# A change to a kernel

A Trainium2 kernel in Tile. Each change is traced through the code before it is run; then its result is given, and at the end why.

## The inputs

From the reference program:

~~~python
D_MODEL = 1024
BATCH = 1
SEQ = 512
DEPTH = 1
D_CONV = D_MODEL // 2
CONV_WIDTH = 31
M_INNER = D_MODEL // 2
M_HEADS = 4
M_HEAD_DIM = M_INNER // M_HEADS
QK_CONV_WIDTH = 4
CHUNK = 64
N_GROUPS = 4
E_PER_GROUP = 8
N_EXPERTS = N_GROUPS * E_PER_GROUP
TOP_K = 2
D_EXPERT = D_MODEL // 2
EXPERT_ROWS = 128
RMS_EPS = 1e-6
LN_EPS = 1e-5
IN_WIDTHS = (D_CONV, D_CONV, M_INNER, M_INNER, M_INNER, M_INNER, M_HEADS, M_HEADS, D_MODEL, D_MODEL)
D_IN = 2 * D_CONV + 4 * M_INNER + 2 * M_HEADS + 2 * D_MODEL
DEPTH_2 = 2
N_A_LAYERS = DEPTH_2 // 2
N_B_LAYERS = DEPTH_2 - N_A_LAYERS
A_HEADS = 8
A_DK = 128
A_DV = 128
A_CONV = 4
A_CHUNK = 64
A_QK = A_HEADS * A_DK
A_V = A_HEADS * A_DV
A_IN = 2 * A_QK + 2 * A_V + 2 * A_HEADS
B_HEADS = 16
B_KV_HEADS = 4
B_GROUP = B_HEADS // B_KV_HEADS
B_DH = 64
B_WINDOW = 128
B_BLOCK = 128
FFN_DIM = 2816
FFN_CONV = 3
EPS = 1e-6
_drawn_inputs = setup_inputs
def setup_inputs(seed=0):
    out = dict(first_inputs(seed))
    for name, value in second_inputs(seed + 1).items():
        if name != "x":
            out[name + "_2"] = value
    return out
def setup_inputs(seed=0):
    import zlib
    import numpy as np
    out = dict(_drawn_inputs(seed))
    spreads = {}
    factors = {'g_norm1': 6.671,
     'conv_dw_b': 5.256,
     'conv_ln_g': 8.0,
     'conv_ln_b': 6.669,
     'qk_conv_b': 7.338,
     'm_norm_g': 8.0,
     'g_norm2': 3.239,
     'b_rg': 8.0,
     'b_re': 8.0,
     'kv_norm_2': 3.631,
     'kv_b_2': 3.668,
     'b_norm_2': 6.147,
     'b_b_q_2': 8.0,
     'b_b_o_2': 9.834,
     'f_conv_b_2': 2.992,
     'b_sinks_2': 7.7}
    for name, (base, spread) in spreads.items():
        noise = np.random.default_rng([zlib.crc32(name.encode()), seed]).standard_normal(out[name].shape)
        drawn = base * np.exp(spread * noise) if base else spread * noise
        out[name] = __import__('jax').numpy.asarray(drawn.astype(out[name].dtype))
    for name, factor in factors.items():
        out[name] = (out[name] * factor).astype(out[name].dtype)
    return out
~~~

## The kernel

This version passes the check below. Parts that the changes do not touch are left out, as marked.

~~~python
from contextlib import ExitStack
import numpy as np
import concourse.bass as bass
import concourse.tile as tile
from concourse import mybir
from concourse.masks import make_identity
F32 = mybir.dt.float32
F32R = mybir.dt.float32r
I32 = mybir.dt.int32
U8 = mybir.dt.uint8
ACTF = mybir.ActivationFunctionType
ALU = mybir.AluOpType
AX = mybir.AxisListType
PSUM = bass.MemoryType.PSUM
DRAM = bass.MemoryType.DRAM
T = 512
NT = 4
D = 1024
KD = 8
EPS = 1e-6
class Net:
    def __init__(self, ctx, tc, a):
        self.ctx, self.tc, self.nc, self.a = ctx, tc, tc.nc, a
        self.pools = {}
        self.n = 0
    def pool(self, name, bufs=1, space=None, ctx=None):
        kw = {} if space is None else {"space": space}
        p = (ctx or self.ctx).enter_context(self.tc.tile_pool(name=name, bufs=bufs, **kw))
        self.pools[name] = p
        return p
    def tl(self, pool, tag, shape, dt=F32, bufs=None):
        self.n += 1
        kw = {} if bufs is None else {"bufs": bufs}
        return self.pools[pool].tile(shape, dt, tag=tag, name=f"{tag}_{self.n}", **kw)
    def act(self, dt=F32, shape=(128, T)):
        return self.tl("act", "act", list(shape), dt)
    def small(self, shape, dt=F32, tag="small"):
        n = 1
        for x in shape[1:]:
            n *= x
        if n >= 64:
            return self.act(dt, shape)
        return self.tl("small", f"{tag}{shape[1:]}{dt}", list(shape), dt)
    def const(self, name, shape, dt=F32):
        return self.pools["cst"].tile(list(shape), dt, name=name, tag=name)
    def setup(self, raw=5, w=3, res=10):
# ... lines 47 to 61 left out
        nc.vector.tensor_copy(out=z[32:40], in_=self.ident[32:40, 32:40])
        nc.scalar.copy(out=self.pick, in_=z)
    def res(self):
        return self.tl("res", "res", [128, T])
    def mm_ps(self):
        return self.tl("ps", "mm", [128, T], F32, bufs=3)
    def wk_ps(self):
        return self.tl("ps", "wk", [128, T], F32, bufs=self.n_wk)
    def raw(self, src, n):
        t = self.tl("raw", "raw", [128, 2048])
        self.nc.sync.dma_start(out=t[:, :n], in_=src)
        return t
    def split_w(self, src, n):
        hi = self.tl("w", "whi", [128, 1024], F32R)
        lo = self.tl("w", "wlo", [128, 1024], F32R)
        self.split(hi[:, :n], lo[:, :n], src)
        return hi, lo
    def split(self, hi, lo, src):
        self.nc.scalar.copy(out=hi, in_=src)
        self.nc.vector.tensor_tensor(out=lo, in0=src, in1=hi.bitcast(F32), op=ALU.subtract)
    def split_act(self, src, scale=None):
        hi, lo = self.act(F32R), self.act(F32R)
        if scale is None:
            self.split(hi, lo, src)
        else:
            self.nc.scalar.activation(out=hi, in_=src, func=ACTF.Copy, scale=scale)
            self.nc.vector.scalar_tensor_tensor(
                out=lo, in0=src, scalar=scale, in1=hi.bitcast(F32), op0=ALU.mult, op1=ALU.subtract)
        return hi, lo
    def dense(self, p, w, x, first=True, last=True, off=0):
        for _ in self.dense_steps(p, w, x, first, last, off):
            pass
    def dense_steps(self, p, w, x, first=True, last=True, off=0):
        wh, wl = w
        n = len(x)
        mm = self.nc.tensor.matmul
        for k, (xh, xl) in enumerate(x):
            s = slice(off + k * 128, off + (k + 1) * 128)
            mm(out=p, lhsT=wh[:, s], rhs=xh, start=first and k == 0, stop=False)
            yield
            mm(out=p, lhsT=wh[:, s], rhs=xl, start=False, stop=False)
            yield
            mm(out=p, lhsT=wl[:, s], rhs=xh, start=False, stop=last and k == n - 1)
            yield
    def rsqrt_cols(self, x, n, scale, eps):
        y = self.small([128, n], tag="rsqrt")
        for _ in self.rsqrt_steps(y, x, n, scale, eps):
            pass
        return y
# ... lines 111 to 131 left out
    def colsums(self, p, src, first=True, last=True, c0=0):
        for i in range(NT):
            self.nc.tensor.matmul(out=p[:, c0 + i:c0 + i + 1], lhsT=src[:, i * 128:(i + 1) * 128], rhs=self.ones,
                                  start=first and i == 0, stop=last and i == NT - 1)
    def sumsq(self, p, hs, gain=None, c0=0, first=True, last=True, direct=False):
        nc = self.nc
        acc = None
        for k, h in enumerate(hs):
            sq = self.act()
            nc.scalar.activation(out=sq, in_=h, func=ACTF.Square, scale=1.0 if gain is None else gain[:, k:k + 1])
            if direct:
                self.colsums(p, sq, first and k == 0, last and k == len(hs) - 1, c0)
            elif k == 0:
                acc = sq
            elif k < len(hs) - 1:
                nc.vector.tensor_tensor(out=acc, in0=acc, in1=sq, op=ALU.add)
            else:
                self.colsums(p, acc, first, False, c0)
                self.colsums(p, sq, False, last, c0)
    def bcast_cols(self, r):
        p = self.wk_ps()
        for i in range(NT):
            self.nc.tensor.matmul(out=p[:, i * 128:(i + 1) * 128], lhsT=r[:, i:i + 1].to_broadcast([128, 128]),
                                  rhs=self.ident, start=True, stop=True)
        return p
    def bcast_sb(self, r):
        pb = self.bcast_cols(r)
        rb = self.act()
        self.nc.scalar.copy(out=rb, in_=pb)
        return rb
    def rms(self, hs, eps=EPS, direct=False):
        p = self.wk_ps()
        self.sumsq(p, hs, direct=direct)
        r = self.rsqrt_cols(p[:, :NT], NT, 1.0 / D, eps)
        return r, self.bcast_sb(r)
    def narrow(self, src, n, x):
# ... lines 168 to 173 left out
        p = self.mm_ps()
        for k, (xh, xl) in enumerate(x):
            mm(out=p[:2 * n], lhsT=wc[:, k], rhs=xh, start=k == 0, stop=False)
            mm(out=p[:n], lhsT=wc[:, k, :n], rhs=xl, start=False, stop=k == KD - 1)
        t, f = self.act(), self.small([128, n])
        nc.scalar.copy(out=t[:2 * n], in_=p[:2 * n])
        nc.vector.tensor_tensor(out=f[:2 * n], in0=self.ident[:2 * n, :n], in1=self.ident[:2 * n, n:2 * n], op=ALU.add)
        o = self.wk_ps()
# ... lines 182 to 197 left out
    def ffn(self, hs, gain, w_up, taps, bias, w_down):
        nc = self.nc
        x = [self.split_act(hs[k], gain[:, k:k + 1]) for k in range(KD)]
        _, rb = self.rms(hs)
        NP = 22
        for half in range(2):
            av = []
            for i in range(half * 11, half * 11 + 11):
# ... lines 206 to 218 left out
                nc.vector.tensor_tensor(out=u, in0=g, in1=ys[1], op=ALU.mult)
                av.append(self.split_act(u))
            new = []
            for m in range(KD):
# ... lines 223 to 227 left out
                h = self.res()
                nc.vector.tensor_tensor(out=h, in0=p, in1=hs[m], op=ALU.add)
                new.append(h)
            hs = new
        return hs
def merge(*gens, fill=None):
    lists = [(g, n) for g, n in gens if g is not None]
    m = len(lists)
    if fill is not None:
        lists.append(fill)
    done = [0] * len(lists)
    alive = [True] * len(lists)
# ... lines 240 to 246 left out
class Delta:
    def delta_consts(self):
        nc = self.nc
        t, c, x, lo, up = (self.act(I32, (128, 128)) for _ in range(5))
        nc.gpsimd.iota(t, pattern=[[0, 128]], base=0, channel_multiplier=1)
        nc.gpsimd.iota(c, pattern=[[1, 128]], base=0, channel_multiplier=0)
        nc.vector.tensor_tensor(out=x, in0=t, in1=c, op=ALU.bitwise_xor)
        nc.vector.tensor_tensor(out=lo, in0=t, in1=c, op=ALU.is_gt)
        nc.vector.tensor_tensor(out=up, in0=c, in1=t, op=ALU.is_gt)
        self.masks = self.const("masks", [128, 14, 64], U8)
        for l in range(7):
            y = self.act(I32, (128, 128))
            nc.vector.tensor_scalar(out=y, in0=x, scalar1=l, scalar2=None, op0=ALU.logical_shift_right)
            for j, m in enumerate((lo, up)):
                b = lambda t: t.rearrange("p (g e c) -> p g e c", e=2, c=1 << l)[:, :, j, :]
                nc.vector.scalar_tensor_tensor(out=self.masks[:, 2 * l + j].rearrange("p (g c) -> p g c", c=1 << l),
                                               in0=b(y), scalar=1.0, in1=b(m), op0=ALU.is_equal, op1=ALU.mult)
    def rows(self, name, p, n):
        nc = self.nc
        t = self.pools["act"].tile([40, T], F32R, tag=name, name=name, bufs=1)
        nc.gpsimd.memset(t.bitcast(F32), 0.0)
        nc.scalar.copy(out=t[0:n], in_=p[0:n])
        nc.vector.tensor_tensor(out=t[32:32 + n], in0=p[0:n], in1=t[0:n].bitcast(F32), op=ALU.subtract)
        return t
    def row_bcast(self, p, rows, h):
        self.nc.tensor.matmul(out=p, lhsT=self.pick[:, h:h + 1].to_broadcast([40, 128]), rhs=rows, start=True, stop=True)
    def delta(self, x2, gf, x, sums, w_gate16, w_head, taps, dtB, alogB, onorm, w_out):
# ... lines 274 to 286 left out
        G = {}
# ... lines 288 to 312 left out
        d = self.small([128, NT, 8])
        nc.vector.tensor_tensor(out=d, in0=G["gl"], in1=G["gc"], op=ALU.subtract)
        nc.scalar.activation(out=G["egc"], in_=G["gc"], func=ACTF.Exp)
        nc.scalar.activation(out=G["egl"], in_=G["gl"], func=ACTF.Exp)
# ... lines 317 to 321 left out
        on = []
        fill = self.dl_gates(w_head, ot, on)
        pre = lambda h: self.dl_pre(st[h], h)
        merge((qkv(1), 3), (pre(0), 2))
        for s in range(9):
            merge((qkv(s + 2) if s < 6 else None, 3), (pre(s + 1) if s < 7 else None, 2),
                  (self.dl_inv(st[s]) if s < 8 else None, 8), (self.dl_scan(st[s - 1], s - 1, ot) if s else None, 5),
                  fill=(fill, 4) if s > 5 else None)
        new = []
        todo = []
        def finish():
            k, p, wp = todo.pop(0)
            self.dense(p, wp, on[7:], first=False, off=7 * 128)
            t, h = self.act(), self.res()
            nc.vector.scalar_tensor_tensor(out=t, in0=x2[k], scalar=gf[:, k:k + 1], in1=rb1, op0=ALU.mult, op1=ALU.mult)
            nc.vector.tensor_tensor(out=h, in0=p, in1=t, op=ALU.add)
            new.append(h)
        while len(on) < 7:
            next(fill)
        for k in range(KD):
            if k % 2 == 0:
# ... lines 343 to 346 left out
            if k == 2:
                for _ in fill:
                    pass
            if k > 1:
# ... lines 351 to 381 left out
    def dl_tile(self, w):
        nc = self.nc
        wp = self.split_w(w, 1024)
        p = self.mm_ps()
        self.dense(p, wp, self.dl_x)
        z = self.act()
        nc.vector.tensor_tensor(out=z, in0=p, in1=self.dl_rb, op=ALU.mult)
        return z
    def dl_proj(self, s, h, w_head, raws):
        nc = self.nc
        w = self.raw(w_head(h), 2048)
        for t, n in enumerate("qkv"):
            if n == "v":
                if h % 2 == 0:
# ... lines 396 to 406 left out
    def dl_gates(self, w_head, ot, on):
        nc = self.nc
        for h in range(8):
# ... lines 410 to 417 left out
            for n in range(NT):
                c = slice(n * 128, n * 128 + 128)
                nc.tensor.transpose(out=pt[:, c], in_=ot[h][:, c], identity=self.ident)
            o = self.act()
            nc.vector.scalar_tensor_tensor(out=o, in0=pt, scalar=self.dl_on, in1=g, op0=ALU.mult, op1=ALU.mult)
            on.append(self.split_act(o))
            yield
    def dl_pre(self, s, h):
# ... lines 426 to 430 left out
        p = self.wk_ps()
        for j, t in enumerate((s["q"], s["k"])):
            sq = self.act()
            nc.scalar.activation(out=sq, in_=t, func=ACTF.Square)
# ... lines 435 to 455 left out
        kT = self.act()
        nc.scalar.copy(out=kT, in_=pk2)
        yield
        pb = self.wk_ps()
        self.row_bcast(pb, self.gc_rows, h)
        dt = self.act()
        for n in range(NT):
            nc.vector.tensor_scalar(out=bl(dt, n), in0=bl(pb, n), scalar1=G["gc"][:, n, h:h + 1], scalar2=0.0,
                                    op0=ALU.subtract, op1=ALU.min)
        nc.scalar.activation(out=dt, in_=dt, func=ACTF.Exp)
        DT = self.act()
        nc.gpsimd.affine_select(out=b3(DT), in_=b3(dt), pattern=[[0, NT], [1, 128]], compare_op=ALU.is_ge, fill=0.0,
                                base=0, channel_multiplier=-1)
        eg = self.act()
# ... lines 470 to 472 left out
        s["qd"] = qd
        pv = self.wk_ps()
        for n in range(NT):
            nc.tensor.transpose(out=bl(pv, n), in_=bl(s["v"], n), identity=self.ident)
        vt = self.act()
        nc.scalar.copy(out=vt, in_=pv)
        s["vt"] = vt
        pG = self.wk_ps()
        for n in range(NT):
            mm(out=bl(pG, n), lhsT=bl(kT, n), rhs=bl(kT, n), start=True, stop=True)
        NTt = self.act()
        for n in range(NT):
            nc.vector.scalar_tensor_tensor(out=bl(NTt, n), in0=bl(pG, n), scalar=G["nbeta"][:, n, h:h + 1],
                                           in1=bl(DT, n), op0=ALU.mult, op1=ALU.mult)
        pA = self.wk_ps()
        for n in range(NT):
            mm(out=bl(pA, n), lhsT=bl(kT, n), rhs=bl(s["q"], n), start=True, stop=True)
        aT = self.act()
        nc.vector.tensor_tensor(out=aT, in0=pA, in1=DT, op=ALU.mult)
        s["aT"] = aT
        s["N"], s["kbe"] = NTt, kbe
        yield
    def dl_inv(self, s):
        nc = self.nc
        mm = nc.tensor.matmul
        b3 = lambda t: t.rearrange("p (n c) -> p n c", n=NT)
        bl = lambda t, n: t[:, n * 128:n * 128 + 128]
        NTt, kbe = s["N"], s["kbe"]
        Tm, Um, Y = self.act(), self.act(), self.act()
        for t in (Tm, Um):
            nc.gpsimd.tensor_copy(out=b3(t), in_=self.ident.unsqueeze(1).to_broadcast([128, NT, 128]))
        nc.gpsimd.memset(Y, 0.0)
        half = lambda t, l, j: t.rearrange("p (n g e c) -> p n g e c", n=NT, e=2, c=1 << l)[:, :, :, j, :]
        c4 = lambda p, l: p[:, :256].rearrange("p (n g c) -> p n g c", n=NT, c=1 << l)
        def put(t, l, j, p):
            m = self.masks[:, 2 * l + j].rearrange("p (g c) -> p g c", c=1 << l)
            nc.vector.copy_predicated(out=half(t, l, j), mask=m.unsqueeze(1).to_broadcast([128, NT, 64 >> l, 1 << l]),
                                      data=p)
        pY = self.wk_ps()
        for n in range(NT):
            nc.tensor.transpose(out=bl(pY, n), in_=bl(NTt, n), identity=self.ident)
        put(Tm, 0, 0, half(pY, 0, 0))
        put(Um, 0, 1, half(NTt, 0, 1))
        yield
        for l in range(1, 7):
            q = lambda p, n: p[:, n * 64:n * 64 + 64]
            pY = self.wk_ps()
            for n in range(NT):
                mm(out=q(pY, n), lhsT=bl(NTt, n), rhs=half(Tm, l, 0)[:, n], start=True, stop=True)
            nc.scalar.copy(out=half(Y, l, 0), in_=c4(pY, l))
            if l < 6:
                pT = self.wk_ps()
                for n in range(NT):
                    mm(out=q(pT, n), lhsT=bl(Um, n), rhs=half(Y, l, 0)[:, n], start=True, stop=True)
                put(Tm, l, 0, c4(pT, l))
                pU = self.wk_ps()
                for n in range(NT):
                    nc.tensor.transpose(out=bl(pU, n), in_=bl(Tm, n), identity=self.ident)
                put(Um, l, 1, half(pU, l, 1))
            else:
                pU = self.wk_ps()
                for n in range(NT):
                    mm(out=q(pU, n), lhsT=bl(Y, n), rhs=half(Um, l, 1)[:, n], start=True, stop=True)
                put(Um, l, 1, c4(pU, l))
            yield
        pc = self.wk_ps()
        for n in range(NT):
            mm(out=bl(pc, n), lhsT=bl(kbe, n), rhs=bl(Um, n), start=True, stop=True)
        kc = self.act()
        nc.scalar.copy(out=kc, in_=pc)
        s["kc"], s["U"] = kc, Um
        yield
    def dl_scan(self, s, h, ot):
        nc, G = self.nc, self.G
        mm = nc.tensor.matmul
        b3 = lambda t: t.rearrange("p (n c) -> p n c", n=NT)
        bl = lambda t, n: t[:, n * 128:n * 128 + 128]
        po = self.tl("ps", "po", [128, T], F32, bufs=1)
        S = None
        for n in range(NT):
            pv = self.wk_ps()
            mm(out=pv[:, :128], lhsT=bl(s["U"], n), rhs=bl(s["vt"], n), start=True, stop=n == 0)
            if n:
                mm(out=pv[:, :128], lhsT=bl(s["kc"], n), rhs=S, start=False, stop=True)
            vn = self.tl("small", "s128", [128, 128], F32, bufs=6)
            nc.vector.tensor_scalar(out=vn, in0=pv[:, :128], scalar1=G["beta"][:, n, h:h + 1], scalar2=None, op0=ALU.mult)
            if n:
                mm(out=bl(po, n), lhsT=bl(s["qd"], n), rhs=S, start=True, stop=False)
            mm(out=bl(po, n), lhsT=bl(s["aT"], n), rhs=vn, start=n == 0, stop=True)
            if n < NT - 1:
                pS = pv[:, 128:256]
                mm(out=pS, lhsT=bl(s["kd"], n), rhs=vn, start=True, stop=True)
                S2 = self.tl("small", "s128", [128, 128], F32, bufs=6)
                if n:
                    nc.vector.scalar_tensor_tensor(out=S2, in0=S, scalar=G["egl"][:, n, h:h + 1], in1=pS,
                                                   op0=ALU.mult, op1=ALU.add)
                else:
                    nc.vector.tensor_copy(out=S2, in_=pS)
                S = S2
            yield
        ss = self.small([128, NT])
        for n in range(NT):
            j = self.tl("small", "s128", [128, 128], F32, bufs=6)
            nc.scalar.activation(out=j, in_=bl(po, n), func=ACTF.Square, accum_out=ss[:, n:n + 1])
        t, t2 = self.small([128, NT]), self.small([128, NT])
        nc.vector.tensor_tensor(out=t, in0=ss, in1=s["rq"], op=ALU.mult)
        nc.vector.tensor_tensor(out=t2, in0=t, in1=s["rq"], op=ALU.mult)
        ro = self.rsqrt_cols(t2, NT, 1.0 / 128, EPS)
        f = self.small([128, NT])
        nc.vector.tensor_tensor(out=f, in0=ro, in1=s["rq"], op=ALU.mult)
        o = self.act()
        nc.vector.tensor_tensor(out=b3(o), in0=b3(po), in1=f.unsqueeze(2).to_broadcast([128, NT, 128]), op=ALU.mult)
        ot[h] = o
        yield
NB = 16
FILL = 12 * [(4, 4, 4)] + 3 * [(4, 4, 3)] + 4 * [(2, 2, 2)]
class Attn:
    def attn_consts(self):
        nc = self.nc
        d = self.const("distM", [128, 256])
        nc.gpsimd.iota(d, pattern=[[-1, 256]], base=128, channel_multiplier=1,
                       allow_small_or_imprecise_dtypes=True)
        nc.gpsimd.affine_select(out=d, in_=d, pattern=[[-1, 256]], compare_op=ALU.is_ge, fill=1e30,
                                base=128, channel_multiplier=1)
        nc.gpsimd.affine_select(out=d, in_=d, pattern=[[1, 256]], compare_op=ALU.is_ge, fill=1e30,
                                base=-1, channel_multiplier=-1)
        self.distM = d
        self.qscale = self.const("qscale", [128, KD])
        self.nslope = self.const("nslope", [128, 16])
        for h in range(16):
            slope = 2.0 ** (-(h + 1) / 2)
            nc.gpsimd.memset(self.nslope[:, h:h + 1], -slope)
            o = 64 * (h % 2)
            nc.gpsimd.memset(self.qscale[o:o + 64, h // 2:h // 2 + 1], 0.125 / slope)
    def attn(self, hs, g_kv, g_q, w_k, b_k, w_v, bvB, w_q, b_q, sinkB, w_o, b_o):
        nc = self.nc
        mm = nc.tensor.matmul
        x = [self.split_act(hs[k], g_kv[:, k:k + 1]) for k in range(KD)]
        r, rb = self.rms(hs)
        bq = self.small([128, KD])
        nc.vector.tensor_tensor(out=bq, in0=b_q, in1=self.qscale, op=ALU.mult)
        nsink = self.small([128, 16])
        nc.vector.tensor_scalar(out=nsink, in0=sinkB, scalar1=-1.0, scalar2=None, op0=ALU.mult)
        kk = [None] * 4
        w = self.raw(w_k, 2048)
        for j in range(2):
            wp = self.split_w(w[:, j * 1024:(j + 1) * 1024], 1024)
            p = self.mm_ps()
            self.dense(p, wp, x)
            z = self.act()
            nc.vector.tensor_tensor(out=z, in0=p, in1=rb, op=ALU.mult)
            nc.scalar.activation(out=z, in_=z, func=ACTF.Identity, bias=b_k[:, j:j + 1])
            for e in range(2):
                hi, lo = kk[2 * j + e] = self.act(F32R), self.act(F32R)
                f = slice(64 * e, 64 * e + 64)
                for o in (e, 1 - e):
                    nc.scalar.copy(out=hi[64 * o:64 * o + 64], in_=z[f])
                    nc.vector.tensor_tensor(out=lo[64 * o:64 * o + 64], in0=z[f], in1=hi[f].bitcast(F32), op=ALU.subtract)
        xq = [self.split_act(hs[k], g_q[:, k:k + 1]) for k in range(KD)]
        w = self.raw(w_v, 2048)
        wv = [self.split_w(w[:, j * 1024:(j + 1) * 1024], 1024) for j in range(2)]
        vt = []
        for i in range(NT):
            p = self.mm_ps()
            for k in range(KD):
                xh, xl = x[k]
                wh, wl = wv[k // 4]
                ws = slice((k % 4) * 256, (k % 4) * 256 + 256)
                ts = slice(i * 128, i * 128 + 128)
                mm(out=p[:, :256], lhsT=xh[:, ts], rhs=wh[:, ws], start=k == 0, stop=False)
                mm(out=p[:, :256], lhsT=xh[:, ts], rhs=wl[:, ws], start=False, stop=False)
                mm(out=p[:, :256], lhsT=xl[:, ts], rhs=wh[:, ws], start=False, stop=k == KD - 1)
            if i % 2 == 0:
                v2 = self.act()
            v = v2[:, (i % 2) * 256:(i % 2) * 256 + 256]
            nc.vector.scalar_tensor_tensor(out=v, in0=p[:, :256], scalar=r[:, i:i + 1], in1=bvB,
                                           op0=ALU.mult, op1=ALU.add)
            vt.append(v)
        qs, oT, new, held, raws = {}, [], [], {}, {}
        def weights(src, m):
            if m % 2 == 0:
                raws[0] = self.raw(src(m // 2), 2048)
            return self.split_w(raws[0][:, (m % 2) * 1024:(m % 2) * 1024 + 1024], 1024)
        def prep(kind, m):
            if kind < 2:
                return weights(w_q if kind == 0 else w_o, m)
        def turn(kind, m, wp):
            if kind == 0:
                p = self.mm_ps()
                yield from self.dense_steps(p, wp, xq)
                z = self.act()
                nc.vector.tensor_tensor(out=z, in0=p, in1=rb, op=ALU.mult)
                nc.scalar.activation(out=z, in_=z, func=ACTF.Identity, scale=self.qscale[:, m:m + 1], bias=bq[:, m:m + 1])
                for o in range(2):
                    q = qs[2 * m + o] = self.act(F32R)
                    h, l = (slice(64 * e, 64 * e + 64) for e in (o, 1 - o))
                    nc.scalar.copy(out=q[h], in_=z[h])
                    nc.vector.tensor_tensor(out=q[l], in0=z[h], in1=q[h].bitcast(F32), op=ALU.subtract)
            elif kind == 1:
                held[m] = self.mm_ps(), wp
                yield from self.dense_steps(held[m][0], wp, oT[:4], last=False)
            else:
                yield from self.dense_steps(*held[m], oT[4:6], first=False, last=False, off=512)
        def turns(units):
            w = prep(*units[0])
            for u, nxt in zip(units, units[1:] + [None]):
                w2 = prep(*nxt) if nxt else None
                yield from turn(*u, w)
                w = w2
        def fill(n):
            for _ in range(n):
                next(work, None)
        work = turns([(0, m) for m in range(KD)] + [(1, m) for m in range(3)] + [(2, m) for m in range(3)])
        with self.tc.manual_schedule(engines={mybir.EngineType.PE}):
            fill(49)
            st = {}
            for i in range(NB + 3):
                if i < NB:
                    g, n = divmod(i, NT)
                    if n == 0:
                        oT += [(self.act(F32R), self.act(F32R)) for _ in range(2)]
                    st[i] = dict(g=g, n=n)
                    self.attn_scores(st[i], [qs[4 * g + h] for h in range(4)], kk[g], nsink, sinkB)
                fill(FILL[i][0])
                if 0 <= i - 1 < NB:
                    self.attn_turn(st[i - 1])
                fill(FILL[i][1])
                if 0 <= i - 2 < NB:
                    self.attn_values(st[i - 2], vt)
                fill(FILL[i][2])
                if 0 <= i - 3:
                    self.attn_out(st.pop(i - 3), oT)
            for _ in work:
                pass
        for m in range(KD):
            if m in held:
                p, wp = held[m]
                self.dense(p, wp, oT[6:], first=False, off=768)
            else:
                wp = weights(w_o, m)
                p = self.mm_ps()
                self.dense(p, wp, oT)
            h = self.res()
            nc.vector.scalar_tensor_tensor(out=h, in0=p, scalar=b_o[:, m:m + 1], in1=hs[m], op0=ALU.add, op1=ALU.add)
            new.append(h)
        return new
    def attn_scores(self, s, qs, kk, nsink, sinkB):
        nc = self.nc
        g, n = s["g"], s["n"]
        nk = 256 if n else 128
        k0 = (n - 1) * 128 if n else 0
        dm = self.distM[:, 256 - nk:]
        qt = slice(n * 128, n * 128 + 128)
        mx = self.small([128, 4])
        ss = s["s"] = []
        col = [slice(j * 256, j * 256 + nk) for j in range(2)]
        ps = []
        for o in range(2):
            p = self.wk_ps()
            for j in range(2):
                for e in range(2):
                    nc.tensor.matmul(out=p[:, col[j]], lhsT=qs[2 * j + o][:, qt], rhs=kk[e][:, k0:k0 + nk],
                                     start=e == 0, stop=e == 1)
            ps.append(p)
        for o in range(2):
            t = self.act()
            for j in range(2):
                h = 2 * j + o
                nc.vector.tensor_tensor_reduce(out=t[:, col[j]], in0=ps[o][:, col[j]], in1=dm, scale=1.0, scalar=-3e38,
                                               op0=ALU.subtract, op1=ALU.max, accum_out=mx[:, h:h + 1])
            ss.append(t)
        hsl = slice(4 * g, 4 * g + 4)
        nm = self.small([128, 4])
        nc.vector.tensor_tensor(out=mx, in0=mx, in1=self.nslope[:, hsl], op=ALU.mult)
        nc.vector.tensor_tensor(out=nm, in0=mx, in1=nsink[:, hsl], op=ALU.min)
        es = self.small([128, 4])
        nc.vector.tensor_tensor(out=es, in0=nm, in1=sinkB[:, hsl], op=ALU.add)
        den = self.small([128, 4])
        for o in range(2):
            for j in range(2):
                h = 2 * j + o
                nc.scalar.activation(out=ss[o][:, col[j]], in_=ss[o][:, col[j]], func=ACTF.Exp,
                                     scale=2.0 ** (-(4 * g + h + 1) / 2), bias=nm[:, h:h + 1], accum_out=den[:, h:h + 1])
        nc.scalar.activation(out=es, in_=es, func=ACTF.Exp)
        nc.vector.tensor_tensor(out=den, in0=den, in1=es, op=ALU.add)
        s["rd"] = self.small([128, 4])
        nc.vector.reciprocal(out=s["rd"], in_=den)
    def attn_turn(self, s):
        nc = self.nc
        nb = 2 if s["n"] else 1
        pts = s["p"] = []
        for j in range(2):
            pt = self.wk_ps()
            t = self.act()
            for o in range(2):
                for b in range(nb):
                    c = slice(o * 256 + b * 128, o * 256 + b * 128 + 128)
                    nc.tensor.transpose(out=pt[:, c], in_=s["s"][j][:, c], identity=self.ident)
            v = lambda x: x if nb == 2 else x.rearrange("p (o k) -> p o k", o=2)[:, :, :128]
            if j == 0:
                nc.vector.tensor_copy(out=v(t), in_=v(pt))
            else:
                nc.scalar.copy(out=v(t), in_=v(pt))
            pts.append(t)
    def attn_values(self, s, vt):
        nc = self.nc
        g, n = s["g"], s["n"]
        nb = 2 if n else 1
        po = self.wk_ps()
        for hh in range(4):
            for b in range(nb):
                c = slice((hh // 2) * 256 + b * 128, (hh // 2) * 256 + b * 128 + 128)
                nc.tensor.matmul(out=po[:, hh * 64:hh * 64 + 64], lhsT=s["p"][hh % 2][:, c],
                                 rhs=vt[n - nb + 1 + b][:, g * 64:g * 64 + 64], start=b == 0, stop=b == nb - 1)
        s["o"] = self.act()
        nc.vector.tensor_tensor(out=s["o"][:, :256].rearrange("p (h d) -> p h d", h=4),
                                in0=po[:, :256].rearrange("p (h d) -> p h d", h=4),
                                in1=s["rd"].unsqueeze(2).to_broadcast([128, 4, 64]), op=ALU.mult)
    def attn_out(self, s, oT):
        n = s["n"]
        qt = slice(n * 128, n * 128 + 128)
        pq = self.wk_ps()
        for j in range(2):
            self.nc.tensor.transpose(out=pq[:, j * 128:j * 128 + 128], in_=s["o"][:, j * 128:j * 128 + 128],
                                     identity=self.ident)
        for j in range(2):
            hi, lo = oT[2 * s["g"] + j]
            self.split(hi[:, qt], lo[:, qt], pq[:, j * 128:j * 128 + 128])
def chain(*gens):
    for g in gens:
        yield from g
class Mixer:
    def ada_step(self, acc, w, cs, k):
        nc = self.nc
        if k == 0:
            nc.vector.tensor_scalar(out=acc, in0=w, scalar1=cs[:, k:k + 1], scalar2=None, op0=ALU.mult)
        else:
            nc.vector.scalar_tensor_tensor(out=acc, in0=w, scalar=cs[:, k:k + 1], in1=acc, op0=ALU.mult, op1=ALU.add)
    def ada_sum(self, accs):
        p = self.wk_ps()
        for j, t in enumerate(accs):
            self.nc.tensor.matmul(out=p[:, j:j + 1], lhsT=t, rhs=self.ones, start=True, stop=True)
        return p
    def ada_put(self, mod, p, b_ada, c, n):
        self.nc.vector.tensor_tensor(out=mod[:, c:c + n], in0=p[:, :n], in1=b_ada[:, c:c + n], op=ALU.add)
    def ada_part(self, w_ada, parts, cs, b_ada, mod):
        for i in parts:
            acc = self.tl("ada", "acc", [128, 1024], F32, 1)
            for k in range(KD):
                w = self.tl("ada", "ada", [128, 1024])
                self.nc.sync.dma_start(out=w, in_=w_ada(i, k // 2)[:, (k % 2) * 1024:(k % 2) * 1024 + 1024])
                self.ada_step(acc, w, cs, k)
                yield
            p = self.ada_sum([acc[:, j * 128:j * 128 + 128] for j in range(8)])
            self.ada_put(mod, p, b_ada, i * 8, 8)
            yield
# ... lines 829 to 869 left out
    def halved(self, name, t):
        o = self.const(name, t.shape)
        self.nc.vector.tensor_scalar(out=o, in0=t, scalar1=0.5, scalar2=None, op0=ALU.mult)
        return o
# ... lines 874 to 905 left out
    def conv_ln(self, ys, g, b, out):
# ... lines 907 to 915 left out
        for i in range(4):
            d = self.act()
            nc.vector.tensor_tensor(out=d, in0=ys[i], in1=mb, op=ALU.subtract)
            ds.append(d)
        self.sumsq(p, ds)
        r = self.rsqrt_cols(p[:, :NT], NT, 1.0 / 512, 1e-5)
        rb = self.bcast_cols(r)
        for i in range(4):
# ... lines 924 to 926 left out
            nc.scalar.activation(out=s, in_=n, func=ACTF.Silu, scale=g[:, i:i + 1], bias=b[:, i:i + 1])
            out.append(self.split_act(s))
            yield
    def ml_gates(self, w8, x, bifB):
# ... lines 931 to 955 left out
        ur, M = self.act(), self.act()[0:4]
        nc.scalar.copy(out=ur[0:4], in_=pr[0:4])
        nc.vector.tensor_tensor_scan(out=M, data0=ur[0:4], data1=ur[0:4], initial=0.0, op0=ALU.max, op1=ALU.max)
        pm = self.wk_ps()
# ... lines 960 to 962 left out
        d = self.small([128, 16])
        nc.vector.tensor_tensor(out=d, in0=f2(nb), in1=pm[:, :16], op=ALU.subtract)
        em = self.const("ml_em", [128, NT, 4])
        nc.scalar.activation(out=f2(em), in_=d, func=ACTF.Exp)
# ... lines 967 to 969 left out
    def ml_proj(self, s, h, w_kqv, x, taps, bias):
        nc = self.nc
        for j in range(2):
            n = 2 - j
            w = self.raw(w_kqv(h, j), n * 1024)
            for e in range(n):
# ... lines 976 to 978 left out
                z = self.act()
                nc.scalar.copy(out=z, in_=p)
                if j == 0:
                    c = (4 if e == 0 else 0) + h
# ... lines 983 to 986 left out
                else:
# ... lines 988 to 991 left out
                    v = self.act()
                    nc.scalar.copy(out=v, in_=pv)
                    s["v"] = v
                yield
    def ml_head(self, s, h, g, out):
# ... lines 997 to 1002 left out
        for n in range(NT):
# ... lines 1004 to 1008 left out
            nc.scalar.activation(out=e, in_=d, func=ACTF.Exp, scale=-1.0)
            nc.gpsimd.affine_select(out=bl(wt, n), in_=e, pattern=[[1, 128]], compare_op=ALU.is_ge, fill=0.0,
                                    base=0, channel_multiplier=-1)
            if n < 3:
# ... lines 1013 to 1016 left out
            P = self.act()
# ... lines 1018 to 1057 left out
    def sig_tiles(self, ws, x, n, out):
        nc = self.nc
        for i in range(n // 2):
            w = self.raw(ws(i), 2048)
            for e in range(2):
                wp = self.split_w(w[:, e * 1024:(e + 1) * 1024], 1024)
                p = self.mm_ps()
                self.dense(p, wp, x)
                s = self.act()
                nc.scalar.activation(out=s, in_=p, func=ACTF.Tanh, scale=0.5)
                out.append(s)
                yield
    def mixer(self, c):
# ... lines 1071 to 1077 left out
        SP, DVE = mybir.EngineType.SP, mybir.EngineType.DVE
        with self.tc.manual_schedule(engines={SP}):
# ... lines 1080 to 1086 left out
            for k in range(KD):
                h = self.act()
                nc.scalar.activation(out=h, in_=ts[k], func=ACTF.Identity, scale=g1[:, k:k + 1], bias=mod[:, k:k + 1])
                x.append(self.split_act(h))
            us = []
            merge((self.glu_conv(c["w_glu"], x, None, None, us), 4), (ada(2), 9))
# ... lines 1093 to 1099 left out
        head = [self.ml_head(st[h], h, mg, hm) for h in range(4)]
        merge((chain(*proj), 12), (ada(3), 9), fill=(conv, 9))
        dense = chain(self.sig_tiles(c["w_o"], x, 4, so), self.sig_tiles(c["w_ga"], x, 8, sga),
                      self.sig_tiles(c["w_gb"], x, 8, sgb))
        merge((conv, 19 * 1.25), (chain(*head), 20 * 1.25), (dense, 20))
        hs = []
        for h in range(4):
            t = self.act()
            nc.vector.scalar_tensor_tensor(out=t, in0=so[h], scalar=1.0, in1=hm[h], op0=ALU.add, op1=ALU.mult)
            hs.append(self.split_act(t))
        for _ in self.conv_ln(ys, c["ln_g"], c["ln_b"], ya):
            pass
        md = []
        late = ada(4, 5)
        for f in range(KD):
# ... lines 1115 to 1119 left out
            self.dense(pa, wp, ya)
            self.dense(pb, wp, hs, off=512)
            t1, t2, m = self.act(), self.act(), self.act()
            nc.vector.scalar_tensor_tensor(out=t1, in0=sga[f], scalar=1.0, in1=pa, op0=ALU.add, op1=ALU.mult)
            nc.vector.scalar_tensor_tensor(out=t2, in0=sgb[f], scalar=1.0, in1=pb, op0=ALU.add, op1=ALU.mult)
            nc.vector.tensor_tensor(out=m, in0=t1, in1=t2, op=ALU.add)
            md.append(self.split_act(m))
        gt = self.halved("gt_half", mod[:, 16:24])
        self.moe_pre(mod, c["g_norm2"], c["w_r"], c["b_r"])
# ... lines 1129 to 1146 left out
NE = 32
R = 84
GR = 3
BIG = 1024.0
FAR = 4096.0
class Moe:
    def moe_prep(self):
        nc = self.nc
        c = {}
        for name, n, pattern, base, ch in (("rev", NE, [[-1, NE]], NE, 0), ("slot", R, [[1, R]], -int(BIG), 0),
                                           ("tokv", NT, [[-256, NT]], int(FAR), -2)):
            c[name] = self.const(name, [128, n])
            nc.gpsimd.iota(c[name], pattern=pattern, base=base, channel_multiplier=ch, allow_small_or_imprecise_dtypes=True)
        self.rev, self.slot, self.tokv = c["rev"], c["slot"], c["tokv"]
        self.yd = self.pools["dram"].tile([2 * T, D], F32, name="yd")
        self.qd = self.pools["dram"].tile([128, NE * 8], F32, name="qd")
        self.od = self.pools["dram"].tile([128, 16], F32, name="od")
# ... lines 1164 to 1192 left out
    def moe_rows(self, x1, rb, hT):
        nc = self.nc
        hs = []
        def scaled(k):
            t, h = self.act(), self.act()
            nc.vector.tensor_tensor(out=t, in0=x1[k], in1=rb, op=ALU.mult)
            nc.scalar.activation(out=h, in_=t, func=ACTF.Identity, scale=self.gg2[:, k:k + 1], bias=self.sh2[:, k:k + 1])
            hs.append(h)
        for k in range(KD):
            scaled(k)
            if k % 2:
                yield
        for k in range(KD):
            p = self.wk_ps()
            for i in range(NT):
                nc.tensor.transpose(out=p[:, i * 128:i * 128 + 128], in_=hs[k][:, i * 128:i * 128 + 128],
                                    identity=self.ident)
            hT.append(self.split_act(p))
            yield
    def first_max(self, x, n, rev, m, o):
# ... lines 1213 to 1227 left out
    def router(self, r, out):
# ... lines 1229 to 1236 left out
        G, E = L[:, :, 0:4], L[:, :, 4:36]
# ... lines 1238 to 1254 left out
        OH, C = self.small([128, NT, NE]), self.small([128, NT + 1, NE])
# ... lines 1256 to 1267 left out
        ps = self.act()
        nc.scalar.copy(out=ps[:, :128 + NE], in_=pp[:, :128 + NE])
        pp3 = pp[:, :128].rearrange("p (n e) -> p n e", n=NT)
        self.qv = self.act(shape=[128, NE, 8])
# ... lines 1272 to 1275 left out
    def router_rest(self, G, gm, m0, m1, oh, pp):
# ... lines 1277 to 1279 left out
        se, pg, dm, ex, s1, rs = (self.small([128, NT], tag="wt") for _ in range(6))
        nc.vector.tensor_tensor(out=d, in0=G, in1=gm.unsqueeze(2).to_broadcast([128, NT, 4]), op=ALU.subtract)
        nc.scalar.activation(out=eg, in_=d, func=ACTF.Exp)
        nc.vector.tensor_reduce(out=se, in_=eg, axis=AX.X, op=ALU.add)
        nc.vector.reciprocal(out=pg, in_=se)
        wt = self.const("wtok", [128, NT, 2])
        nc.vector.tensor_tensor(out=dm, in0=m1, in1=m0, op=ALU.subtract)
        nc.scalar.activation(out=ex, in_=dm, func=ACTF.Exp)
        nc.vector.tensor_scalar(out=s1, in0=ex, scalar1=1.0, scalar2=None, op0=ALU.add)
# ... lines 1289 to 1292 left out
        V = []
# ... lines 1294 to 1330 left out
    def places(self, s, q):
        self.nc.vector.tensor_tensor(out=s, in0=self.slot.unsqueeze(1).to_broadcast([128, NT, R]),
                                     in1=q.unsqueeze(2).to_broadcast([128, NT, R]), op=ALU.is_equal)
    def ex_rows(self, hT, qs, xs):
        nc = self.nc
        n = len(qs)
        s = self.tl("y", "s", [128, NT, GR * R], F32R)
        for i, q in enumerate(qs):
            self.places(s[:, :, i * R:(i + 1) * R], q)
        for k in range(KD):
# ... lines 1341 to 1345 left out
            x = self.act(F32R)
            nc.scalar.copy(out=x[:, :2 * n * R], in_=p[:, :2 * n * R])
            for i in range(n):
                xs[i].append((x[:, i * R:(i + 1) * R], x[:, (n + i) * R:(n + i + 1) * R]))
            yield s
    def three(self, outs, l, w, first, last):
        (lh, ll), (wh, wl) = l, w
        for p, (x, y) in enumerate(((lh, wh), (lh, wl), (ll, wh))):
            for i, o in enumerate(outs):
                self.nc.tensor.matmul(out=o[:R], lhsT=x, rhs=y[:, i * T:(i + 1) * T], start=first and p == 0,
                                      stop=last and p == 2)
# ... lines 1357 to 1372 left out
    def ex_turn(self, a):
        nc = self.nc
        p = self.tl("ps", "xg", [128, T], F32, bufs=2)
        for k in range(4):
            nc.tensor.transpose(out=p[:, k * R:(k + 1) * R], in_=a[:R, k * 128:k * 128 + 128], identity=self.ident[:R, :R])
        ah, al = self.act(F32R), self.act(F32R)
        self.split(ah[:, :4 * R], al[:, :4 * R], p[:, :4 * R])
        return ah, al
    def ex_down(self, a, w_dn, rows):
# ... lines 1382 to 1391 left out
        for i in range(2):
            nc.scalar.copy(out=y[:R, i * T:(i + 1) * T], in_=ys[i][:R])
        nc.gpsimd.indirect_dma_start(out=self.yd, out_offset=bass.IndirectOffsetOnAxis(ap=rows, axis=0), in_=y[:R],
                                     in_offset=None, bounds_check=2 * T - 1, oob_is_err=False)
# ... lines 1396 to 1402 left out
        def side(q):
            nonlocal t
            next(rows, None)
            if q == 1 and a is not None:
                t = self.ex_turn(a)
# ... lines 1408 to 1421 left out
    def moe_more(self, hT, w_gu, w_dn):
# ... lines 1423 to 1425 left out
        with tc.For_i(0, n) as i:
# ... lines 1427 to 1429 left out
            nc.sync.dma_start(out=sh, in_=self.od[:, bass.ds(i, 1)])
            nc.vector.tensor_scalar(out=q, in0=qv[:, 0:4], scalar1=sh, scalar2=None, op0=ALU.subtract)
            x = [[]]
            for s in self.ex_rows(hT, [q], x):
# ... lines 1434 to 1441 left out
    def moe_combine(self, x1, mod, gf, gain):
# ... lines 1443 to 1457 left out
        def first(j):
            for i in range(NT):
                a, b = ys[j, i, 0], ys[j, i, 1]
                nc.scalar.activation(out=a, in_=a, func=ACTF.Copy, scale=self.wt[:, i, 0:1])
                nc.vector.scalar_tensor_tensor(out=b, in0=b, scalar=self.wt[:, i, 1:2], in1=a, op0=ALU.mult, op1=ALU.add)
        def second(k):
            p = self.mm_ps() if k % 2 else self.wk_ps()
            for i in range(NT):
                c = (k % 4) * 128
                nc.tensor.transpose(out=p[:, i * 128:i * 128 + 128], in_=ys[k // 4, i, 1][:, c:c + 128], identity=self.ident)
            t = self.res()
            nc.vector.scalar_tensor_tensor(out=t, in0=p, scalar=mod[:, 40 + k:41 + k], in1=x1[k], op0=ALU.mult,
                                           op1=ALU.add)
            x2.append(t)
        def third(k):
            x.append(self.split_act(x2[k], gg[:, k:k + 1]))
            sq = self.act()
            nc.scalar.activation(out=sq, in_=x2[k], func=ACTF.Square)
            for i in range(NT):
                nc.tensor.matmul(out=sums[:, 2 * i:2 * i + 2], lhsT=sq[:, i * 128:i * 128 + 128], rhs=g2[:, k],
                                 start=k + i == 0, stop=k == KD - 1 and i == NT - 1)
# ... lines 1479 to 1488 left out
    def two_norms(self, sums):
        nc = self.nc
        sv = sums[:, :8].rearrange("p (n c) -> p c n", c=2)
        v = self.small([128, 2, NT])
        t = self.small([128, NT])
        nc.vector.tensor_scalar(out=v[:, 0], in0=sv[:, 0], scalar1=1.0 / D, scalar2=EPS, op0=ALU.mult, op1=ALU.add)
        nc.vector.tensor_scalar(out=t, in0=v[:, 0], scalar1=EPS, scalar2=None, op0=ALU.mult)
        nc.vector.scalar_tensor_tensor(out=v[:, 1], in0=sv[:, 1], scalar=1.0 / D, in1=t, op0=ALU.mult, op1=ALU.add)
        rr = self.rsqrt_cols(v.rearrange("p c n -> p (c n)"), 8, 1.0, 0.0)
        return rr[:, 0:4], rr[:, 4:8]
VEC = [("c", 8), ("b_ada", 48), ("g_norm1", 8), ("g_norm2", 8), ("g_final", 8), ("dw_b", 4), ("ln_g", 4), ("ln_b", 4),
# ... lines 1500 to 1502 left out
ROW = [("b_if", 8), ("b_r", 36), ("dt", 8), ("alog", 8), ("sink", 16), ("b_v", 256)]
def views(t, spec):
    out, o = {}, 0
    for name, n in spec:
        out[name] = t[:, o:o + n]
        o += n
    return out
class Kernel(Net, Delta, Attn, Mixer, Moe):
    def run(self):
# ... lines 1512 to 1517 left out
        def load_consts():
            nc.sync.dma_start(out=vec[:, 64:], in_=a["vec"][:, 64:])
            nc.sync.dma_start(out=row, in_=a["row"].to_broadcast([128, nr]))
# ... lines 1521 to 1550 left out
        with ExitStack() as ph:
            self.pool("act", 50, ctx=ph)
            with ExitStack() as q:
                self.pool("ps", 1, PSUM, ctx=q)
                self.n_wk = 4
                x2, x, sums = self.moe_combine(x1, mod, c["g_final"], c["a_norm"])
                hs = self.delta(x2, c["g_final"], x, sums, a["a_g"], two("a_h"), c["a_w"], c["dt"],
                                c["alog"], c["a_onorm"], two("a_o"))
            with ExitStack() as q:
                self.pool("ps", 1, PSUM, ctx=q)
                self.n_wk = 5
                for l in range(2):
                    hs = self.ffn(hs, c["f_norm"][:, 8 * l:8 * l + 8], lambda i: a["f_up"][l, i],
                                  c["f_w"][:, 3 * l:3 * l + 3], c["f_b"][:, 44 * l:44 * l + 44],
                                  lambda s, m: a["f_dn"][l, s, m])
                    if l == 0:
                        hs = self.attn(hs, c["kv_norm"], c["b_norm"], a["b_k"][0], c["b_k"], a["b_v"], c["b_v"],
                                       two("b_q"), c["b_q"], c["sink"], two("b_o"), c["b_o"])
                p = self.wk_ps()
                self.sumsq(p, hs)
                rb = self.bcast_cols(self.rsqrt_cols(p[:, :NT], NT, 1.0 / D, EPS))
                for k in range(KD):
                    o = self.act()
                    nc.vector.scalar_tensor_tensor(out=o, in0=hs[k], scalar=c["final"][:, k:k + 1], in1=rb,
                                                   op0=ALU.mult, op1=ALU.mult)
                    nc.sync.dma_start(out=a["out"][k], in_=o)
# ... lines 1577 to 1579 left out
    def tiles(w):
        k, n = w.shape
        return w.reshape(k // 128, 128, n // 128, 128).transpose(2, 1, 0, 3).reshape(n // 128, 128, k)
    def pairs(t):
        return t.reshape(len(t) // 2, 2, 128, -1).transpose(0, 2, 1, 3).reshape(len(t) // 2, 128, -1)
# ... lines 1585 to 1621 left out
def kernel(**inputs):
# ... lines 1623 to 1626 left out
    for name, x in host_layout({k: np.asarray(v) for k, v in inputs.items()}).items():
        arrays[f"in_{name}_dram"] = x
        args[name] = nc.dram_tensor(f"in_{name}_dram", x.shape, mybir.dt.from_np(x.dtype), kind="ExternalInput").ap()
    args["out"] = nc.dram_tensor("out_0_dram", (KD, 128, T), F32, kind="ExternalOutput").ap()
# ... lines 1631 to 1635 left out
~~~

## The check

Each version is built for the chip and then run in the instruction-level simulator with its race detector on. The run must end, and the outputs must be finite and agree with the reference within bounds. A version can fail by a data race, a semaphore race, a deadlock, NaN or inf, wrong values, a read of memory that it has not written, or a refusal by the build. The simulator fills memory that was never written with NaN and refuses most reads of bytes that still belong to an earlier tile. Tile gives a tile its slot at its first write; tiles of one tag take their slots in the order in which the code first writes them, while other ready work may be reordered; a deadlock over slots is found when the kernel is built.

## Change 1, to the kernel above

~~~diff
--- before.py
+++ after.py
@@ -585,7 +585,7 @@
         ot[h] = o
         yield
 NB = 16
-FILL = 12 * [(4, 4, 4)] + 3 * [(4, 4, 3)] + 4 * [(2, 2, 2)]
+FILL = 10 * [(4, 4, 4)] + [(4, 4, 2)] + 4 * [(3, 3, 3)] + 4 * [(2, 2, 1)]
 class Attn:
     def attn_consts(self):
         nc = self.nc
@@ -613,7 +613,7 @@
         nc.vector.tensor_tensor(out=bq, in0=b_q, in1=self.qscale, op=ALU.mult)
         nsink = self.small([128, 16])
         nc.vector.tensor_scalar(out=nsink, in0=sinkB, scalar1=-1.0, scalar2=None, op0=ALU.mult)
-        kk = [None] * 4
+        kk, zk = [None] * 4, []
         w = self.raw(w_k, 2048)
         for j in range(2):
             wp = self.split_w(w[:, j * 1024:(j + 1) * 1024], 1024)
@@ -621,16 +621,11 @@
             self.dense(p, wp, x)
             z = self.act()
             nc.vector.tensor_tensor(out=z, in0=p, in1=rb, op=ALU.mult)
+            zk.append(z)
             nc.scalar.activation(out=z, in_=z, func=ACTF.Identity, bias=b_k[:, j:j + 1])
-            for e in range(2):
-                hi, lo = kk[2 * j + e] = self.act(F32R), self.act(F32R)
-                f = slice(64 * e, 64 * e + 64)
-                for o in (e, 1 - e):
-                    nc.scalar.copy(out=hi[64 * o:64 * o + 64], in_=z[f])
-                    nc.vector.tensor_tensor(out=lo[64 * o:64 * o + 64], in0=z[f], in1=hi[f].bitcast(F32), op=ALU.subtract)
-        xq = [self.split_act(hs[k], g_q[:, k:k + 1]) for k in range(KD)]
         w = self.raw(w_v, 2048)
         wv = [self.split_w(w[:, j * 1024:(j + 1) * 1024], 1024) for j in range(2)]
+        xq = []
         vt = []
         for i in range(NT):
             p = self.mm_ps()
@@ -648,6 +643,14 @@
             nc.vector.scalar_tensor_tensor(out=v, in0=p[:, :256], scalar=r[:, i:i + 1], in1=bvB,
                                            op0=ALU.mult, op1=ALU.add)
             vt.append(v)
+            xq += [self.split_act(hs[k], g_q[:, k:k + 1]) for k in (2 * i, 2 * i + 1)]
+        for j, z in enumerate(zk):
+            for e in range(2):
+                hi, lo = kk[2 * j + e] = self.act(F32R), self.act(F32R)
+                f = slice(64 * e, 64 * e + 64)
+                for o in (e, 1 - e):
+                    nc.scalar.copy(out=hi[64 * o:64 * o + 64], in_=z[f])
+                    nc.vector.tensor_tensor(out=lo[64 * o:64 * o + 64], in0=z[f], in1=hi[f].bitcast(F32), op=ALU.subtract)
         qs, oT, new, held, raws = {}, [], [], {}, {}
         def weights(src, m):
             if m % 2 == 0:
@@ -684,7 +687,7 @@
                 next(work, None)
         work = turns([(0, m) for m in range(KD)] + [(1, m) for m in range(3)] + [(2, m) for m in range(3)])
         with self.tc.manual_schedule(engines={mybir.EngineType.PE}):
-            fill(49)
+            fill(61)
             st = {}
             for i in range(NB + 3):
                 if i < NB:
~~~

### Trace

1. The hunks in order.
- `FILL` gets new counts, 19 entries, read as `FILL[i][0..2]` for i = 0..18.
- `zk` is a new list.
- The `kk` build and the `xq` build leave their old place; `z` (tag `act`) is kept in `zk`.
- `xq` is built two pairs per trip of the v loop.
- The `kk` build runs after the v loop, reading `zk`.
- `fill(49)` becomes `fill(61)`.

2. Yields of `work`. `dense_steps` yields three times per k. Kind 0: 24 per unit, 8 units, 192. Kind 1 on `oT[:4]`: 12 each, 36. Kind 2 on `oT[4:6]`: 6 each, 18. Total 246. Old sum: 49 + 144 + 33 + 24 = 250. New sum: 61 + 120 + 10 + 36 + 20 = 247. Both cover 246.

3. Is `qs` filled in time? The code after `yield from` of unit m runs at call 24(m+1)+1. Trip i reads `qs[4g..4g+3]`, units 2g and 2g+1, needing 49, 97, 145, 193 calls.
- i=0: 61 ≥ 49.
- i=4: 61 + 48 = 109 ≥ 97.
- i=8: 61 + 96 = 157 ≥ 145.
- i=12: 61 + 120 + 10 + 9 = 200 ≥ 193.
Every key exists before its read.

4. Do the kind-1 matmuls read `oT[:4]` before it is written? Call 193 emits the first one. Before i=11 the count is 191; the fills of i=11 give 194, 197, 200. `oT[:4]` belongs to g=0 and g=1; its last writer is `attn_out(st[7])`, run at i=10 after `fill(FILL[10][2])`. Call 193 falls in i=11, later. The slice `oT[:4]` holds four pairs by then. This closes.

5. Kind 2 reads `oT[4:6]`, last written by `attn_out(st[11])` at the end of i=14. Kind 2 starts at call 229. Counts: end of i=11 is 200, i=12 209, i=13 218, i=14 227. At i=15 `fill(2)` makes calls 228 and 229. Call 229 follows the end of i=14, so the order holds with one call to spare. The last trip ends at 247; `oT[6:]` is read only after the loop.

6. PSUM tag `mm`, three slots. Unit 7's tile is read at call 193, before `held[0]` is written. Three held tiles are then live, released in the final loop for m = 0..2 before m=3 takes one. `wk` use is untouched.

7. Weight tags. Each unit's `prep(nxt)` keeps the same sequence; only its place among the attention steps moves. The three held `wp` pairs fill whi/wlo (default w=3; the actual call is left out) with kind 2 needing none. The order of `w_k`, `w_v`, `w_q` loads is the same.

8. Values of `kk`. `zk.append(z)` stores the tile; the in-place bias activation follows in program order, and the copies read `z` later, so they see biased values. Lambda capture plays no part: `for j, z in enumerate(zk)` gives `kk[0..3]`. `xq` is appended as k = 0,1, 2,3, 4,5, 6,7, in order.

9. The moved DVE subtract with o = 1-e has `in0=z[f]`, `in1=hi[f]`, both starting at partition 64e, so the same quadrant; no pair of the hang kind described in the Trainium skill's VectorE page arises. Operands are all SBUF.

10. Slots of tag `act`, 50 in this phase. Live at the end of the v loop: `x` 16 (last read in trip i=3), `rb` 1, `zk` 2, `v2` 2, `xq` 16 at most, giving 37. Then `x` is free and `kk` adds 8: 1+2+2+16+8 = 29. The old code peaked at x 16 + rb + kk 8 + xq 16 + v2 2 = 43. Lower now.

11. Slots in the loop, with q running half a unit ahead. Fixed through i=7: `xq` 16, `rb` 1, `kk` up to 8, v 2. At i=7 (145 to 157 calls): `kk[0]` is free, so 6; `oT` 8; q tiles 4..7 until scores of i=7 end, plus q 8..11, 8; fixed 19. Sum 41. In flight: scores 2, st[6] s 2 and p 2, st[5] p 2, o up to 2: about 50 at the crudest, but q 4..7 and `kk[1]` free after the scores matmuls. The old schedule completed unit 5 during fills of i=7 (call 145 at its last fill); the new one completes it in i=6's... count: 61+84 = 145 at the end of i=6. So q 10, 11 and one `z` are live one trip earlier. At scores of i=7: 41, plus st[6] s 2, st[5] p 2, st[4] o 1 = 46, plus 2 new = 48. At i=11: `kk` 4, `oT` 12, q 8..13 six; `oT[:4]` stays live. At i=12, `xq` and `rb` are gone. At end of i=6: fixed 19, kk 6, oT 8, q 4..9 six, in flight 5, `z` plus two q: 47. All stay under 50, by two.

12. Weighing. No certain fault was found. The tightest points are the read of `oT[4:6]` at call 229, closed by the count 227 at the end of i=14, and the `act` peak near 48 of 50, where a slot deadlock remains possible. The forecast is a pass.

Verdict before the run: it passes the check (chance of passing: 80 in 100).

### Result

The version passed the check.

## Why change 1 passed

A near version read memory that it had not written, or went out of bounds:

~~~text
RuntimeError: Attempt to read data for sbuf tensor act_4175_17969 (id: 3396) accessed memory that's potentially conflicting with
  - act_3985_17174 (line 34, 
~~~

From that version to this one:

~~~diff
--- before.py
+++ after.py
@@ -586,5 +586,5 @@
         yield
 NB = 16
-FILL = 12 * [(4, 4, 4)] + 3 * [(3, 3, 2)] + 4 * [(2, 2, 2)]
+FILL = 10 * [(4, 4, 4)] + [(4, 4, 2)] + 4 * [(3, 3, 3)] + 4 * [(2, 2, 1)]
 class Attn:
     def attn_consts(self):
~~~

The tightest place is the first kind-2 matmul, `self.dense_steps(*held[m], oT[4:6], first=False, last=False, off=512)`. The eight q units yield 192 times and the three kind-1 units 36 times, so call 229 emits it. It reads all 512 columns of the hi tile of `oT[4]`. Columns 384 to 511 are written by `attn_out(st.pop(i - 3), oT)` at i=14, after `fill(FILL[i][2])`.

The rule comes from the code and the check: a read traced before its writer gets no dependency on it, and the simulator refuses most reads of bytes that still belong to an earlier tile. At most 228 calls may precede that `attn_out`.

This `FILL` gives 61 + 120 + 10 + 36 = 227. The near version gives 61 + 144 + 24 = 229, so its matmul precedes the write. Its message, a read of `act_4175_17969` conflicting with `act_3985_17174`, is likely that hi tile and the slot's earlier owner; the message does not name the roles. The kernel before the change stood at 49 + 144 + 33 = 226. On a chip, stale bytes would likely enter `held[0]` (not run).

The trace in hindsight. Step 5 decided it: 227 calls at the end of i=14, with the read of `oT[4:6]` at call 229. The near version's failure fits that boundary.

Step 11 holds false counts. One is "in flight 5 ... 47" at the end of i=6. The last fill runs before `attn_out(st[3])`, so that `o` tile is also live: 6 in flight. The others count `oT` tiles from their `self.act(F32R)` call, but a tile takes its slot at its first write. The four tiles of g=1 are first written by `attn_out(st[4])` at the end of i=7, and those of g=2 by `attn_out(st[8])` at the end of i=11. So `oT` holds 4 slots, not 8, at the end of i=6 and at the scores of i=7, and 8, not 12, at the scores of i=11. The totals at the end of i=6 and at the scores of i=7 are 44, and the peak near 48 in step 12 rests on the overcount.

The doubt in step 12 about a slot deadlock on `act` is settled, since the kernel built and ran. Step 7 rested on the default `w=3`, as the call to `setup` is left out.

To carry over. When the fill counts that interleave a generator with a loop change, number the call that first reads each buffer written by the loop. Compare it with the running count at that buffer's last writer, including the fills earlier in the same trip.
